# A change to a kernel

A Trainium2 kernel in raw Bass. Each change is traced through the code before it is run; then its result is given, and at the end why.

## The inputs

From the reference program:

~~~python
D_MODEL = 1024
BATCH = 1
SEQ = 128
DEPTH = 1
DEC_BATCH = 1
DEC_SEQ = 512
PAST_LEN = 128
GRID_W = 64
N_BRANCH = 4
BRANCH_WIDTH = D_MODEL // 4
FT_GROUPS = 4
FT_GROUP = BRANCH_WIDTH // FT_GROUPS
RW_HEAD = 64
RW_HEADS = BRANCH_WIDTH // RW_HEAD
RW_LORA_W = 32
RW_LORA_A = 32
RW_LORA_G = 64
RW_GN_EPS = 64e-5
GLA_HEADS = 4
GLA_DV = BRANCH_WIDTH // GLA_HEADS
GLA_DK = GLA_DV // 2
GLA_KEY_WIDTH = GLA_HEADS * GLA_DK
GLA_RANK = 16
GLA_TAU = 16.0
GLA_CHUNK = 64
CONV_W = 3
N_EXPERTS = 64
EXPERT_FF = 256
SHARED_FF = 256
TOP_K = 8
N_GROUPS = 8
TOPK_GROUPS = 4
ROUTED_SCALE = 2.5
MOE_BLOCK = 128
NORM_EPS = 1e-6
IN_SIZES = (BRANCH_WIDTH,
            BRANCH_WIDTH, BRANCH_WIDTH, BRANCH_WIDTH,
            2 * RW_LORA_W, 2 * RW_LORA_A, RW_LORA_G,
            GLA_KEY_WIDTH, GLA_KEY_WIDTH, BRANCH_WIDTH,
            2 * GLA_RANK, BRANCH_WIDTH,
            BRANCH_WIDTH, BRANCH_WIDTH, BRANCH_WIDTH,
            N_BRANCH * D_MODEL)
~~~

The reference program's inputs, by name, type and shape:

~~~text
x_prompt: float32 [1, 128, 1024]
x_sample: float32 [1, 512, 1024]
state_rwkv: float32 [1, 1, 2, 4, 64, 64]
state_gla: float32 [1, 1, 2, 4, 32, 64]
c: float32 [1, 1024]
c_ctx: float32 [1024]
w_mod: float32 [1, 1024, 6144]
b_mod: float32 [1, 6144]
g_norm_mix: float32 [1, 1024]
g_norm_ffn: float32 [1, 1024]
w_in: float32 [1, 1024, 6880]
rw_w0: float32 [1, 2, 256]
rw_w_up: float32 [1, 2, 32, 256]
rw_a0: float32 [1, 2, 256]
rw_a_up: float32 [1, 2, 32, 256]
rw_g_up: float32 [1, 64, 256]
rw_k_k: float32 [1, 256]
rw_k_a: float32 [1, 256]
rw_r_k: float32 [1, 4, 64]
rw_ln_w: float32 [1, 256]
rw_ln_b: float32 [1, 256]
gla_a_up: float32 [1, 2, 16, 128]
gla_a_b: float32 [1, 2, 128]
gla_norm: float32 [1, 256]
conv_w: float32 [1, 3, 256]
w_branch: float32 [1, 4, 256, 1024]
w_out: float32 [1, 1024, 1024]
w_router: float32 [1, 1024, 64]
b_router: float32 [1, 64]
we_gate: float32 [1, 64, 1024, 256]
we_up: float32 [1, 64, 1024, 256]
we_down: float32 [1, 64, 256, 1024]
ws_gate: float32 [1, 1024, 256]
ws_up: float32 [1, 1024, 256]
ws_down: float32 [1, 256, 1024]
g_final: float32 [1024]
~~~

## The kernel

This version passes the check below. Parts that the changes do not touch are left out, as marked.

~~~python
from contextlib import ExitStack
import numpy as np
import concourse.bass as bass
from concourse import mybir
F32, U32, I32 = mybir.dt.float32, mybir.dt.uint32, mybir.dt.int32
ALU = mybir.AluOpType
ACT = mybir.ActivationFunctionType
AX = mybir.AxisListType
P = 128
D = 1024
KD = D // P
T_LAT, T_CTX = 512, 128
T = T_LAT + T_CTX
NT = T // P
# ... lines 15 to 28 left out
(IDENT, HEADS, LT, GT, LE, GE, LEV_F, LEV_B) = (0, 1, 2, 3, 4, 5, 6, 13)
(ONES, GBLK, C_END) = (20, 21, 23)
# ... lines 31 to 36 left out
    def link(self, ins):
        ins.then_inc(self.sem, 1)
        self.k += 1
        self.eng.wait_ge(self.sem, self.base + self.k)
    def laps(self, n, per):
        return _Laps(self, n, per)
class _Laps:
    def __init__(self, chain, n, per):
        self.chain, self.n, self.per = chain, n, per
    def __enter__(self):
        c = self.chain
        self.start = c.k
        self.fori = c.eng.Fori(0, self.n)
# ... lines 50 to 83 left out
def norm_and_project(nc, m):
# ... lines 85 to 87 left out
    with Tools(nc, "norm_and_project") as a:
# ... lines 89 to 116 left out
        with nc.Block() as block:
            @block.sync
            def _(sp):
# ... lines 120 to 127 left out
                sp.dma_start(m.const[:, 0:P], m.constants[:, 0:P]).then_inc(ident_in, 16)
# ... lines 129 to 139 left out
                sp.dma_start(flat(rows[:]), m.b_mod[:, 2 * D:6 * D].to_broadcast([2, 4 * D])).then_inc(rows_in, 16)
                sp.dma_start(g_row[:], m.g_norm_ffn.to_broadcast([2, D])).then_inc(rows_in, 16)
                sp.dma_start(m.const[:, P:], m.constants[:, P:]).then_inc(const_in, 16)
# ... lines 143 to 179 left out
            def _(dve):
# ... lines 181 to 188 left out
                dve.tensor_reduce(sel[:], m.const[:, 0:P].rearrange("p (j g) -> p g j", j=GROUPS)[:, 0:2, :], AX.X, ALU.add
                                  ).then_inc(sel_ok, 1)
                for t in range(NT):
# ... lines 192 to 195 left out
                    ch.link(dve.reciprocal(rstd[:, t:t + 1], rms[:, t:t + 1]))
# ... lines 197 to 204 left out
                over_groups = lambda ap: ap.unsqueeze(2).to_broadcast([P, KD, 2])
# ... lines 206 to 235 left out
            def _(pe):
# ... lines 237 to 271 left out
                for t in range(NT):
# ... lines 273 to 275 left out
                    for k in range(KD):
                        mm = pe.transpose(ps[:, t % 2, k * P:(k + 1) * P], xn[:, t % 2, k::KD], m.const[:, 0:P])
# ... lines 278 to 361 left out
def head_sum(pe, m, ps, src):
    for c in range(2):
        for lo, hi in ((0, 512), (512, T)):
            mm = pe.matmul(ps[:, c, lo:hi], m.const[:, HEADS * P:(HEADS + 1) * P], src[:, c, lo:hi],
                           start=True, stop=True)
    return mm
def project_and_prepare(nc, m, r):
    C0 = -float(np.exp(-0.5))
    KK_AT, ZW, ZA, GATE_AT, BONUS_AT = (10, 0), ((10, 1), (12, 1)), ((11, 0), (13, 0)), (17, 0), (17, 1)
    with Tools(nc, "rwkv_prepare") as a:
# ... lines 372 to 387 left out
        with nc.Block() as block:
# ... lines 389 to 454 left out
            def _(dve):
# ... lines 456 to 463 left out
                ch.link(dve.reciprocal(rec[:], rec[:]))
                ch.link(dve.tensor_mul(kk[:], kk[:], rec[:]))
                for d in range(2):
# ... lines 467 to 471 left out
                    for c in range(2):
                        mid = half[:, c, :].unsqueeze(2).to_broadcast([P, NQ, CHUNK])
# ... lines 474 to 555 left out
def rwkv_scan(nc, m, r):
# ... lines 557 to 563 left out
    with Tools(nc, "rwkv_scan") as a:
# ... lines 565 to 583 left out
        mask = lambda n: masks[:, n, :].unsqueeze(1).to_broadcast([P, 4, C])
        asks = lambda n: masks[:, n, :].bitcast(U32).unsqueeze(1).to_broadcast([P, 4, C])
# ... lines 586 to 593 left out
        with nc.Block() as block:
# ... lines 595 to 612 left out
            def _(pool):
                pool.memset(kept[:], 0.0).then_inc(zeroed, 1)
                pool.wait_ge(masks_in, 16)
                def identity(s):
                    for d in range(2):
                        if s >= 2:
                            pool.wait_ge(U_mm[d], 2 * (s - 1))
                        pool.tensor_copy(XX[d][:, s % 2].rearrange("p k n t -> p (k n) t"),
                                         masks[:, IDENT64, :].unsqueeze(1).to_broadcast([P, 8, C])).then_inc(eye[d], 1)
# ... lines 622 to 634 left out
            def _(pe):
                ident = lambda par: m.const[rows(par), C * par:C * par + C]
# ... lines 637 to 871 left out
            def _(dve):
                def gates(d, n):
                    i = min(chunk(d, n), chunk(d, n + 1))
                    return step[d][:, :, i:i + 1].to_broadcast([P, 2, C])
                def mid(d, n):
                    q = chunk(d, n)
                    return r.mid[d][:, :, q:q + 1].to_broadcast([P, 2, C])
# ... lines 879 to 899 left out
                def grow_state(n, d):
# ... lines 901 to 915 left out
                    elif n + 1 < 2 * NT:
# ... lines 917 to 963 left out
def gla_and_merge(nc, m):
# ... lines 965 to 969 left out
    cs = lambda n: m.const[:, n * P:(n + 1) * P]
# ... lines 971 to 978 left out
    with Tools(nc, "gla_and_merge") as a:
# ... lines 980 to 1006 left out
        wide = ps[:, 4:8, :].rearrange("p (c k) n -> p c (k n)", c=2)
# ... lines 1008 to 1020 left out
        with nc.Block() as block:
            @block.sync
            def _(sp):
# ... lines 1024 to 1031 left out
                def define(r, n):
                    sp.dma_start(unused[:, r:r + n, :], m.const[:, 0:D].unsqueeze(1).to_broadcast([P, n, D])
# ... lines 1034 to 1091 left out
            def _(pe):
# ... lines 1093 to 1151 left out
                for j in range(2 * NF):
                    half_tile(j // 2, j % 2)
                    if j == 0:
                        pe.wait_ge(y_ready, 1)
                        head_sum(pe, m, wide, y).then_inc(y_mm, 1)
                    if j == 1:
                        pe.wait_ge(y_ready, 2)
                        head_sum(pe, m, wide, y2).then_inc(y_mm, 1)
                    if j == 2:
                        pe.wait_ge(up_in, 32)
                        pe.wait_ge(y_ready, 3)
                        for d in range(2):
                            at = slice(GA + 32 * d, GA + 32 * d + 16)
                            for lo, hi in ((0, 512), (512, T)):
                                mm = pe.matmul(wide[:, d, lo:hi], up[at, :], pr[at, GDGA, lo:hi], start=True, stop=True)
                        mm.then_inc(up_mm, 1)
                    if j == 3:
                        pe.wait_ge(x_out, 2)
                        for t in range(NT):
                            for c in range(2):
                                mm = pe.transpose(work[:, (2 * t + c) * P:(2 * t + c + 1) * P],
                                                  pr[:, GV + c, t * P:(t + 1) * P], m.const[:, 0:P])
# ... lines 1174 to 1176 left out
                    if j == TURN_AT:
                        pe.wait_ge(prods, 2)
                        pe.wait_ge(copied, NR)
                        for d in range(2):
                            for t in range(NT):
                                mm = pe.transpose(work[:, (NT * d + t) * P:(NT * d + t + 1) * P],
                                                  kd[:, d, t * P:(t + 1) * P], m.const[:, 0:P])
# ... lines 1184 to 1187 left out
                    if j == NORM_AT:
                        pe.wait_ge(o_ready, 1)
                        head_sum(pe, m, wide, o2).then_inc(o_sum, 1)
            @block.scalar
            def _(act):
# ... lines 1193 to 1222 left out
                for d in range(2):
                    act.activation(x[d], wide[:, d, 0:T], ACT.Identity, bias=m.vec[:, GAB + d:GAB + d + 1]
# ... lines 1225 to 1254 left out
            def _(dve):
                ch = Chain(dve, dve_chain)
                mask = m.const[:, GBLK * P:(GBLK + 2) * P]
# ... lines 1258 to 1264 left out
                def gates(d):
# ... lines 1266 to 1271 left out
                    whole = tiles(b)[:, :, P - 1:P].to_broadcast([P, NT, P])
# ... lines 1273 to 1283 left out
                def start(n):
# ... lines 1285 to 1290 left out
                    dve.tensor_sub(diff[n % BUF].rearrange("p (n w) -> p n w", w=2 * w), c,
                                   c[:, :, at:at + 1].to_broadcast([P, T // (2 * w), 2 * w])).then_inc(from_mid, 1)
# ... lines 1293 to 1307 left out
                def copy(n):
# ... lines 1309 to 1313 left out
                    for d in dirs:
                        hold = asks(cs(IDENT if li is None else (LEV_F, LEV_B)[d] + li).bitcast(U32), n)
                        c = dve.copy_predicated(
                            asks(flat(sc[d][:]), n).rearrange("p (t n) w -> p t n w", t=NT * H),
                            hold.unsqueeze(1).to_broadcast([P, NT * H, HP // w, w]),
# ... lines 1319 to 1338 left out
                ch.link(dve.scalar_tensor_tensor(out=y, in0=wide[:, :, 0:T], scalar=-1.0 / 64, in1=y, op0=ALU.mult,
# ... lines 1340 to 1343 left out
                dve.tensor_scalar(y2, wide[:, :, 0:T], 1.0 / 64, 64e-5, ALU.mult, ALU.add).then_inc(y_ready, 1)
                dve.wait_ge(y_rms, 1)
                ch.link(dve.reciprocal(y2, y2))
# ... lines 1347 to 1359 left out
                for j in range(ROUND_AT, 2 * NF):
# ... lines 1361 to 1388 left out
                    if j == NORM_AT:
                        dve.wait_ge(o_sum, 1)
                        dve.tensor_scalar(o2, wide[:, :, 0:T], 1.0 / 64, EPS, ALU.mult, ALU.add).then_inc(o_ready, 1)
                    if j == NORM_AT + 1:
                        dve.wait_ge(o_rms, 1)
                        ch.link(dve.reciprocal(o2, o2))
# ... lines 1395 to 1401 left out
                        ch.link(dve.tensor_add(to, to, part[:, (NF - 1) % 2, :]))
N_EXP, N_GRP, TOP_K, TOP_G, FF = 64, 8, 8, 4, 256
STRIP, PARTS = 32, T // 32
QUADS = N_EXP // 4
MIN_BLOCKS, MAX_BLOCKS, MAX_ROUNDS = T * TOP_K // P, 174, 44
IDX_BLOCKS = MAX_BLOCKS + 2
LARGE, SMALL = (6, 4, 4, 2), (4, 3, 3, 2)
ROUND_LARGE, ROUND_SMALL = sum(LARGE) // 4, sum(SMALL) // 4
TAB = 8
(V_EXPERT, V_DONE) = (0, 4)
COUNTS = (N_LARGE, N_SMALL, LAP_SMALL, N_LAPS, LAST_LAP, N_ROUNDS) = range(6)
(C_IOTA, C_P, C_TOK, C_REV, C_REV_P, C_LANE, C_LIMIT, C_EVEN, C_TURN, C_J, C_EDGE, C_EDGE_MORE, C_SIZE, C_SIZE_MORE,
 C_TURN_SIZE, C_DONE, C_FIRST, C_FIRST_MORE, C_CAP, C_LAST) = np.cumsum(
    [0, 64, 1, NT, 64, 1, 3, 4 * 64, 8, 3, 4, 3, 3, 3, 3, 3, 4, 64, 64, 64]).tolist()
def group(t):
    return 0 if t == CTX else 1
class Room:
    def __init__(self, *regions):
        self.regions, self.used = regions, [0] * len(regions)
    def take(self, shape, dt=F32):
        n = int(np.prod(shape[1:]))
        at = next(i for i, r in enumerate(self.regions) if self.used[i] + n <= r.shape[1])
        ap = self.regions[at][:, self.used[at]:self.used[at] + n]
        self.used[at] += n
        ap = ap if dt == F32 else ap.bitcast(dt)
        names = "abc"[:len(shape) - 1]
        sizes = dict(zip(names, shape[1:]))
        return ap.rearrange(f"p ({' '.join(names)}) -> p {' '.join(names)}", **sizes)
SLOTS, GU, DN = 4, KD * 2 * FF, 2 * D
SHARED = SLOTS - 1
def place_experts(m):
    gu, dn = m.slots[:, 0:SLOTS * GU], m.slots[:, SLOTS * GU:]
    m.w_gu = gu.rearrange("p (s j c k n) -> p s j c k n", s=SLOTS, j=2, c=2, k=KD // 2)
    m.w_dn = dn.rearrange("p (s k n) -> p s k n", s=SLOTS, k=2)
    free = flat(m.w_out_sb)
    part = lambda at, n: free[:, at:at + n]
    pairs = lambda ap: ap.rearrange("p (b f) -> p b f", b=2)
    m.exp_y, m.exp_xg = pairs(part(0, 2 * D)), pairs(part(2 * D, 2 * D))
    m.exp_xT = part(4 * D, 2 * D).rearrange("p (b k t) -> p b k t", b=2, k=KD)
    m.exp_sg, m.exp_hs, m.exp_hsT = (pairs(part(6 * D + 2 * FF * n, 2 * FF)) for n in range(3))
    m.wide = part(6 * D + 6 * FF, 4 * P).rearrange("p (j e) -> p j e", e=N_EXP)
    beyond = flat(m.proj[:])[:, KD * D + NT * D:]
# ... lines 1444 to 1449 stand in the diff
    m.shared_sg, m.shared_hs, m.shared_hsT = part(0, FF), pairs(part(FF, 2 * FF)), pairs(part(3 * FF, 2 * FF))
    m.list_f = part(5 * FF, 4 * P).rearrange("p (g q j) -> p g q j", g=4, q=4)
    m.list_u = part(5 * FF + 4 * P, P).bitcast(U32)
def output_and_route(nc, m):
    with Tools(nc, "output_and_route") as a:
        w_out = m.w_out_sb
        room = Room(m.slots[:, 0:3 * GU], m.slots[:, SLOTS * GU:SLOTS * GU + 3 * DN])
        w_r = room.take([P, KD, N_EXP])
        mod = room.take([P, 2, 3, D])
        sq = room.take([P, D])
        h2, h2_quarters = room.take([P, 2, D]), room.take([P, 2, D])
        h2T = [m.merged[:, :, t * P:(t + 1) * P] for t in range(NT)]
        ss, rms = room.take([P, NT]), room.take([P, NT])
# ... lines 1463 to 1469 stand in the diff
        idx_u, idx_g, eq_g = room.take([P, 8], U32), room.take([P, 8]), room.take([P, TOP_G, N_GRP])
        e8, idx_e = room.take([P, 8]), m.idx_e
        eq = room.take([P, NT, TOP_K, N_EXP])
        wide = room.take([P, TOP_K, N_EXP])
# ... lines 1474 to 1480 stand in the diff
        over, above = room.take([P, 4, N_EXP]), room.take([P, 4, QUADS])
        limits, even, half = room.take([P, 1]), room.take([P, QUADS // 2]), room.take([P, 1])
        large, rounds, blocks, ends = (room.take([P, QUADS]), room.take([P, QUADS]), room.take([P, QUADS]),
                                       room.take([P, 3, QUADS]))
        past, past_end, quad, start, inside, large3 = (room.take([P, 3, QUADS]), room.take([P, 3, QUADS]), *(
            room.take([P, 3]) for n in range(4)))
        turns, turn, strip, edge, edges = (room.take([P, 2, 3]), room.take([P, 2]), room.take([P, 2, 4]), room.take([P, 2, 3]),
                                           room.take([P, 2, 4, 3]))
        size, size_turn, slot = room.take([P, 2, 3]), room.take([P, 2, 3]), room.take([P, 3, 4])
        rank, found = room.take([P, 3, 4]), room.take([P, 3, 4])
        at_rank = flat(eq)[:, 0:12 * N_EXP].rearrange("p (r e) -> p r e", r=12)
        before_round, done4, scal = room.take([P, 1]), room.take([P, 4]), room.take([P, len(COUNTS)])
        begin, first, of_expert, diag2 = (room.take([P, QUADS]), room.take([P, 4, QUADS]), room.take([P, 2]),
                                          room.take([P, 2, N_EXP]))
        list_row8 = room.take([P, 2, 4])
        tab = room.take([P, TAB], I32)
        ps_mix, ps_t, ps_r = a.ps("ps_mix", [P, D]), a.ps("ps_t2", [P, D]), a.ps("ps_r", [P, 512])
        ps_gu, ps_y = a.ps("ps_gu", [P, 2 * FF]), a.ps("ps_y", [P, D])
        (w_in, r_in, mix_mm, mix_out, sq_ok, ms_ok, rms_ok, h2_ok, h2_store, turned, h2T_ok, r_mm, r_out, gu_mm, sig_ok,
         hs_ok, hs_turned, hsT_ok, y_mm, y_out, m_ok, pos_mm, pos_ok, zeroed, list_zero, addr_ok, scattered, cnt_mm,
         tab_ok, tab_store, tab_in, e_chain, quarters_ok, move_ok, move_mm, row_ok, row_mm) = a.sems(*(f"e_{n}" for n in (
            "w_in", "r_in", "mix_mm", "mix_out", "sq_ok", "ms_ok", "rms_ok", "h2_ok", "h2_store", "turned", "h2T_ok", "r_mm",
            "r_out", "gu_mm", "sig_ok", "hs_ok", "hs_turned", "hsT_ok", "y_mm", "y_out", "m_ok", "pos_mm", "pos_ok",
            "zeroed", "list_zero", "addr_ok", "scattered", "cnt_mm", "tab_ok", "tab_store", "tab_in", "chain",
            "quarters_ok", "move_ok", "move_mm", "row_ok", "row_mm")))
        list_rows, list_in = a.sems("e_list_rows", "e_list_in")
        iota_e, iota_p = rc[:, C_IOTA:C_IOTA + N_EXP], rc[:, C_P:C_P + 1]
        given = lambda at, n: rc[:, at:at + n]
        ident, ones, before = (m.const[:, n * P:(n + 1) * P] for n in (IDENT, ONES, LT))
        row = lambda ap, n: ap.unsqueeze(1).to_broadcast([P, n, ap.shape[1]])
        with nc.Block() as block:
            @block.sync
            def _(sp):
                for i, g in enumerate((0, 1)):
                    for j, r in enumerate((2, 3, 4)):
                        sp.dma_start(mod[:, g, j, :], m.mod_dram[g, r:r + 1, :].to_broadcast([P, D])
                                     ).then_inc(w_in, 16)
                sp.dma_start(w_r[:], m.w_router[0].rearrange("(p k) n -> p k n", k=KD)).then_inc(r_in, 16)
                sp.dma_start(bias[:], m.b_router.to_broadcast([P, N_EXP])).then_inc(r_in, 16)
                sp.dma_start(rc[:], m.route_constants).then_inc(r_in, 16)
                for c, ap in enumerate((m.ws_gate, m.ws_up)):
                    sp.dma_start(m.w_gu[:, SHARED, :, c].rearrange("p j k n -> p j (k n)"),
# ... lines 1523 to 1532 left out
                sp.dma_start(m.table[:], m.tab_dram.rearrange("b c -> (b c)").unsqueeze(0)).then_inc(tab_in, 16)
# ... lines 1534 to 1536 left out
            def _(pool):
# ... lines 1538 to 1548 left out
                def scatter(t):
                    pool.wait_ge(addr_ok, t + 1)
                    for j in range(TOP_K):
# ... lines 1552 to 1562 left out
                pool.wait_ge(scattered, 16 * NT * TOP_K)
# ... lines 1564 to 1643 left out
            def _(act):
# ... lines 1645 to 1665 left out
                for t in range(NT):
# ... lines 1667 to 1671 left out
                    act.activation(score[:, t, :], ps_r[:, 0:N_EXP], ACT.Sigmoid).then_inc(r_out, 1)
# ... lines 1673 to 1678 left out
            def _(dve):
# ... lines 1680 to 1686 left out
                    ch.link(dve.tensor_mul(h2[:, t % 2, :], ps_mix[:], mod[:, g, 0, :]))
                    dve.tensor_add(m.x[:, t, :], m.x[:, t, :], h2[:, t % 2, :]).then_inc(mix_out, 1)
                def norm(t):
                    g = group(t)
                    dve.wait_ge(sq_ok, t + 1)
                    dve.tensor_scalar(ss[:, t:t + 1], ss[:, t:t + 1], 1.0 / D, EPS, ALU.mult, ALU.add
                                      ).then_inc(ms_ok, 1)
                    dve.wait_ge(rms_ok, t + 1)
                    ch.link(dve.reciprocal(rms[:, t:t + 1], rms[:, t:t + 1]))
                    ch.link(dve.scalar_tensor_tensor(out=h2[:, t % 2, :], in0=m.x[:, t, :], scalar=rms[:, t:t + 1],
                                                     in1=mod[:, g, 2, :], op0=ALU.mult, op1=ALU.mult))
                    dve.tensor_add(h2[:, t % 2, :], h2[:, t % 2, :], mod[:, g, 1, :]).then_inc(h2_ok, 1)
                def silu(t):
                    dve.wait_ge(sig_ok, t + 1)
                    if t >= 2:
                        dve.wait_ge(hs_turned, t - 1)
                    ch.link(dve.tensor_mul(hs[:, t % 2, :], sg[:], ps_gu[:, 0:FF]))
                    dve.tensor_mul(hs[:, t % 2, :], hs[:, t % 2, :], ps_gu[:, FF:]).then_inc(hs_ok, 1)
                def choose(t):
                    dve.wait_ge(r_out, t + 1)
                    ch.link(dve.tensor_add(sel[:], score[:, t, :], bias[:]))
                    for g in range(N_GRP):
                        s = dve.max(top[:, g, :], sel[:, g * 8:(g + 1) * 8])
                    ch.link(s)
                    ch.link(dve.tensor_add(gs[:], top[:, :, 0], top[:, :, 1]))
                    ch.link(dve.max(g8[:], gs[:]))
                    ch.link(dve.max_index(idx_u[:], g8[:], gs[:]))
                    ch.link(dve.tensor_copy(idx_g[:], idx_u[:]))
                    ch.link(dve.tensor_tensor(eq_g[:], iota_e[:, 0:N_GRP].unsqueeze(1).to_broadcast([P, TOP_G, N_GRP]),
                                              idx_g[:, 0:TOP_G].unsqueeze(2).to_broadcast([P, TOP_G, N_GRP]),
                                              ALU.is_equal))
                    ch.link(dve.tensor_reduce(gm[:], eq_g[:].rearrange("p j g -> p g j"), AX.X, ALU.add))
                    ch.link(dve.tensor_scalar(pen[:], gm[:], 1.0, 1e30, ALU.subtract, ALU.mult))
                    members = lambda ap: ap.rearrange("p (g e) -> p g e", e=8)
                    of_group = lambda ap: ap.unsqueeze(2).to_broadcast([P, N_GRP, 8])
                    ch.link(dve.tensor_mul(members(selm[:]), members(sel[:]), of_group(gm[:])))
                    ch.link(dve.tensor_add(members(selm[:]), members(selm[:]), of_group(pen[:])))
                    ch.link(dve.max(e8[:], selm[:]))
                    ch.link(dve.max_index(idx_u[:], e8[:], selm[:]))
                    ch.link(dve.tensor_copy(idx_e[:, t, :], idx_u[:]))
                    ch.link(dve.tensor_tensor(eq[:, t], row(iota_e, TOP_K),
                                              idx_e[:, t, :].unsqueeze(2).to_broadcast([P, TOP_K, N_EXP]),
# ... lines 1729 to 1739 stand in the diff
                    dve.wait_ge(pos_ok, t + 1)
                    ch.link(dve.tensor_mul(wide[:], eq[:, t], row(pos_in[:], TOP_K)))
                    ch.link(dve.tensor_reduce(pos8[:, t, :], wide[:], AX.X, ALU.add))
                    ch.link(dve.scalar_tensor_tensor(out=addr[:, t, :], in0=idx_e[:, t, :], scalar=float(T),
                                                     in1=pos8[:, t, :], op0=ALU.mult, op1=ALU.add))
                    dve.tensor_copy(addr_u[:, t, :], addr[:, t, :]).then_inc(addr_ok, 1)
                dve.wait_ge(w_in, 16 * 6)
                residual(0)
                norm(0)
                dve.wait_ge(r_in, 16 * 6)
                ch.link(dve.tensor_copy(tok_u[:], rc[:, C_TOK:C_TOK + NT]))
                residual(1)
                norm(1)
                for t in range(NT):
                    if t + 2 < NT:
                        residual(t + 2)
                    if t >= 1:
                        places(t - 1)
                    if t + 2 < NT:
                        norm(t + 2)
                    elif t + 2 == NT:
                        silu(0)
                    choose(t)
                places(NT - 1)
                silu(1)
                dve.wait_ge(cnt_mm, 1)
                ch.link(dve.tensor_copy(cnt[:], ps_r[:, 0:N_EXP]))
                ch.link(dve.scalar_tensor_tensor(out=key[:], in0=cnt[:], scalar=float(N_EXP), in1=given(C_REV, N_EXP),
                                                 op0=ALU.mult, op1=ALU.add))
                ch.link(dve.tensor_mul(tmp[:], cnt[:], ident[:, 0:N_EXP]))
                ch.link(dve.tensor_reduce(cnt_p[:], tmp[:], AX.X, ALU.add))
                ch.link(dve.scalar_tensor_tensor(out=key_p[:], in0=cnt_p[:], scalar=float(N_EXP), in1=given(C_REV_P, 1),
                                                 op0=ALU.mult, op1=ALU.add))
                ch.link(dve.tensor_scalar(hit[:], key[:], key_p[:], None, ALU.is_gt))
                ch.link(dve.tensor_reduce(rank_p[:], hit[:], AX.X, ALU.add))
                ch.link(dve.tensor_scalar(hit[:], iota_e, rank_p[:], None, ALU.is_equal))
                ch.link(dve.tensor_scalar(moved[:, 0, :], hit[:], cnt_p[:], None, ALU.mult))
                dve.tensor_scalar(moved[:, 1, :], hit[:], iota_p, None, ALU.mult).then_inc(move_ok, 1)
                dve.wait_ge(move_mm, 1)
                ch.link(dve.tensor_copy(flat(by_rank), ps_r[:, 0:2 * N_EXP]))
                by = lambda ap, *shape: ap.to_broadcast([P, *shape])
                ch.link(dve.tensor_tensor(over[:], by(by_rank[:, 0:1, :], 4, N_EXP),
                                          given(C_LIMIT, 4 * N_EXP).rearrange("p (r e) -> p r e", r=4), ALU.is_gt))
                ch.link(dve.tensor_reduce(above[:], over[:].rearrange("p r (j g) -> p r g j", j=4), AX.X, ALU.max))
                ch.link(dve.tensor_reduce(limits[:], above[:, 0, :], AX.X, ALU.add))
                ch.link(dve.tensor_scalar(even[:], given(C_EVEN, QUADS // 2), limits[:], None, ALU.is_lt))
                ch.link(dve.tensor_reduce(half[:], even[:], AX.X, ALU.add))
                ch.link(dve.tensor_scalar(half[:], half[:], 1.0, None, ALU.max))
                ch.link(dve.tensor_scalar(large[:], given(C_IOTA, QUADS), 0.5, half[:], ALU.mult, ALU.is_lt))
                ch.link(dve.tensor_reduce(rounds[:], above[:, 1:4, :].rearrange("p r g -> p g r"), AX.X, ALU.add))
# ... lines 1790 to 1792 left out
                for lane, of in enumerate((blocks, blocks, rounds)):
                    ch.link(dve.tensor_tensor_scan(ends[:, lane, :], ones[:, 0:QUADS], of[:], 0.0, ALU.mult, ALU.add))
                ch.link(dve.tensor_tensor(past[:], ends[:], by(given(C_LANE, 3).unsqueeze(2), 3, QUADS), ALU.is_le))
                ch.link(dve.tensor_reduce(quad[:], past[:], AX.X, ALU.add))
                ch.link(dve.tensor_mul(past_end[:], past[:], ends[:]))
                ch.link(dve.tensor_reduce(start[:], past_end[:], AX.X, ALU.max))
                ch.link(dve.tensor_sub(inside[:], given(C_LANE, 3), start[:]))
                ch.link(dve.tensor_scalar(large3[:], quad[:], 0.5, half[:], ALU.mult, ALU.is_lt))
                ch.link(dve.tensor_tensor(turns[:], by(inside[:, 0:2].unsqueeze(2), 2, 3),
                                          by(given(C_TURN, 3).unsqueeze(1), 2, 3), ALU.is_ge))
                ch.link(dve.tensor_reduce(turn[:], turns[:], AX.X, ALU.add))
                ch.link(dve.scalar_tensor_tensor(out=inside[:, 0:2], in0=turn[:], scalar=-float(ROUND_LARGE), in1=inside[:, 0:2],
                                                 op0=ALU.mult, op1=ALU.add))
                ch.link(dve.scalar_tensor_tensor(out=strip[:], in0=by(inside[:, 0:2].unsqueeze(2), 2, 4), scalar=4.0,
                                                 in1=by(given(C_J, 4).unsqueeze(1), 2, 4), op0=ALU.mult, op1=ALU.add))
                wider = by(large3[:, 0:2].unsqueeze(2), 2, 3)
                ch.link(dve.tensor_mul(edge[:], wider, by(given(C_EDGE_MORE, 3).unsqueeze(1), 2, 3)))
                ch.link(dve.tensor_add(edge[:], edge[:], by(given(C_EDGE, 3).unsqueeze(1), 2, 3)))
                ch.link(dve.tensor_tensor(edges[:], by(strip[:].unsqueeze(3), 2, 4, 3), by(edge[:].unsqueeze(2), 2, 4, 3),
                                          ALU.is_ge))
                ch.link(dve.tensor_reduce(slot[:, 0:2, :], edges[:], AX.X, ALU.add))
                ch.link(dve.tensor_copy(slot[:, 2, :], given(C_J, 4)))
                ch.link(dve.scalar_tensor_tensor(out=rank[:], in0=slot[:], scalar=float(QUADS), in1=by(quad[:].unsqueeze(2), 3, 4),
                                                 op0=ALU.mult, op1=ALU.add))
                ch.link(dve.tensor_tensor(at_rank[:], row(iota_e, 12), by(flat(rank).unsqueeze(2), 12, N_EXP), ALU.is_equal))
                ch.link(dve.tensor_mul(at_rank[:], at_rank[:], row(by_rank[:, 1, :], 12)))
                ch.link(dve.tensor_reduce(flat(found), at_rank[:], AX.X, ALU.add))
                ch.link(dve.tensor_mul(size[:], wider, by(given(C_SIZE_MORE, 3).unsqueeze(1), 2, 3)))
                ch.link(dve.tensor_add(size[:], size[:], by(given(C_SIZE, 3).unsqueeze(1), 2, 3)))
                ch.link(dve.tensor_mul(size_turn[:], by(turn[:].unsqueeze(2), 2, 3), by(given(C_TURN_SIZE, 3).unsqueeze(1), 2, 3)))
                ch.link(dve.tensor_sub(size[:], size_turn[:], size[:]))
                ch.link(dve.tensor_mul(edges[:], edges[:], by(size[:].unsqueeze(2), 2, 4, 3)))
                ch.link(dve.tensor_reduce(list_row8[:], edges[:], AX.X, ALU.add))
                ch.link(dve.tensor_add(list_row8[:], list_row8[:], strip[:]))
                ch.link(dve.scalar_tensor_tensor(out=list_row8[:], in0=by(turn[:].unsqueeze(2), 2, 4), scalar=float(LARGE[0]),
# ... lines 1828 to 1833 left out
                ch.link(dve.tensor_reduce(before_round[:], past[:, 2, :], AX.X, ALU.max))
# ... lines 1835 to 1854 left out
                ch.link(dve.tensor_mul(first[:], by(large[:].unsqueeze(1), 4, QUADS), by_slot(C_FIRST_MORE)))
                ch.link(dve.tensor_add(first[:], first[:], by_slot(C_FIRST)))
                ch.link(dve.scalar_tensor_tensor(out=first[:], in0=by(begin[:].unsqueeze(1), 4, QUADS), scalar=4.0, in1=first[:],
                                                 op0=ALU.mult, op1=ALU.add))
                for n, of in enumerate((flat(first), given(C_CAP, N_EXP))):
                    ch.link(dve.tensor_mul(tmp[:], of, hit[:]))
                    ch.link(dve.tensor_reduce(of_expert[:, n:n + 1], tmp[:], AX.X, ALU.add))
# ... lines 1862 to 1868 left out
                ch.link(dve.tensor_copy(m.iota_e, iota_e))
# ... lines 1870 to 1872 left out
                ch.link(dve.tensor_copy(m.list_f, m.list_u.rearrange("p (g j) -> p g j", g=4).unsqueeze(2).to_broadcast(
                    [P, 4, 4, P // 4])))
def combine(a, m, ps, rows_ready):
    RING, ON_PE, LAPS = TOP_K, 5, 2
    room = Room(m.slots)
# ... lines 1878 to 1887 left out
    def on_sync(sp):
        for g in range(2):
            sp.dma_start(gate[:, g, :], m.mod_dram[g, 5:6, :].to_broadcast([P, D])).then_inc(vec_in, 16)
        sp.dma_start(gf[:], m.g_final.unsqueeze(0).to_broadcast([P, D])).then_inc(vec_in, 16)
# ... lines 1892 to 1898 left out
    def on_gpsimd(pool):
        rows_ready(pool)
        for n in range(NT * TOP_K):
            t, j = n // TOP_K, order[n % TOP_K]
            if t >= LAPS and j < ON_PE:
                pool.wait_ge(used, (t - LAPS) * ON_PE + j + 1)
            elif t >= LAPS:
                pool.wait_ge(added, (t - LAPS) * (TOP_K - ON_PE) + j - ON_PE + 1)
# ... lines 1907 to 1927 left out
    def on_vector(dve):
        rows_ready(dve)
        ch = Chain(dve, chain)
        def diagonals(t):
            dve.tensor_mul(diag[:, t % 2], m.const[:, 0:P].unsqueeze(1).to_broadcast([P, ON_PE, P]),
                           m.weight[:, t, 0:ON_PE].unsqueeze(2).to_broadcast([P, ON_PE, P])).then_inc(diag_ok, 1)
# ... lines 1934 to 1936 left out
        for t in range(NT):
            acc = m.acc[:, t, :]
            for j in range(ON_PE, TOP_K):
                dve.wait_ge(got[t % LAPS][j], 16 * (t // LAPS + 1))
                dve.scalar_tensor_tensor(out=acc, in0=rows[:, t % LAPS, j, :], scalar=m.weight[:, t, j:j + 1],
                                         in1=acc, op0=ALU.mult, op1=ALU.add).then_inc(added, 1)
                dve.wait_ge(added, t * (TOP_K - ON_PE) + j - ON_PE + 1)
# ... lines 1944 to 1954 left out
            ch.link(dve.reciprocal(rms[:, t:t + 1], rms[:, t:t + 1]))
# ... lines 1956 to 1960 left out
def experts(nc, m):
    Q = 4
    with Tools(nc, "experts") as a:
# ... lines 1964 to 1978 left out
        ident = m.const[:, 0:P]
        pool_done, list_turn, list_ok = a.sems("b_pool_done", "b_list_turn", "b_list_ok")
        list2_in, list2_ok, list2_turn, y_chain = a.sems("b_list2_in", "b_list2_ok", "b_list2_turn", "b_y_chain")
        pos8, at_row, at_cap, turns3 = m.pos8, *(a.sb(n, [P, NT, TOP_K]) for n in ("at_row", "at_cap", "turns3"))
# ... lines 1983 to 1985 left out
        def entry(eng, row, c, low, top):
            return eng.value_load(m.table[0:1, bass.ds(TAB * row + c, 1)], min_val=low, max_val=top)
# ... lines 1988 to 1994 left out
        with nc.Block() as block:
            @block.sync
            def _(sp):
                total = laps(sp)
                of = lambda ap, e: ap[0][bass.ds(e, 1)]
# ... lines 2000 to 2003 left out
                def load_gu(e, s):
                    for c, ap in enumerate((m.we_gate, m.we_up)):
                        sp.dma_start(w_gu[:, s, :, c].rearrange("p j k n -> p j (k n)"),
                                     of(ap, e).rearrange("a (p j k) n -> p (a j) (k n)", j=2, k=KD // 2)
                                     ).then_inc(gu_in[s], 16)
                def load_dn(e, s):
                    down = of(m.we_down, e).rearrange("a (k p) n -> k p (a n)", p=P)
# ... lines 2011 to 2038 left out
                with sp.Fori(2, n) as v:
# ... lines 2040 to 2050 left out
            def _(pool):
# ... lines 2052 to 2086 left out
                with pool.Fori(2, n) as i:
# ... lines 2088 to 2099 left out
            def _(pe):
# ... lines 2101 to 2181 left out
                with pe.Fori(0, n_large) as i:
                    rounds(LARGE, 1, 2 * i, i)
                with pe.Fori(0, n_small) as i:
# ... lines 2185 to 2187 left out
            def _(act):
# ... lines 2189 to 2192 left out
                def copy_y(b, i):
                    act.wait_ge(y_mm, 4 * i + 2 * b + 2)
                    act.wait_ge(y_store[b], 16 * i)
                    act.activation(y[:, b, 512:D], ps_y[:, 512:D], ACT.Copy).then_inc(y_half_ok[1][b], 1)
# ... lines 2197 to 2199 left out
                def lap(i):
                    gate(0, i)
                    copy_y(1, i - 1)
                    copy_hs(0, i)
                    gate(1, i)
                    copy_y(0, i)
# ... lines 2206 to 2223 left out
                gate(1, 0)
                copy_y(0, 0)
                copy_hs(1, 0)
                lap(1)
                with act.Fori(2, n) as i:
                    lap(i)
                copy_y(1, last_lap(act))
                sum_scalar(act)
            @block.vector
            def _(dve):
                n = laps(dve)
                dve.wait_ge(list_turn, 1)
                dve.tensor_scalar(idx_all[:, 0:P, :].rearrange("p r g -> p g r"),
                                  ps_gu[:, 0, :].rearrange("p (g r) -> p g r", g=Q),
                                  float(Q), m.vec[:, QUAD:QUAD + 1], ALU.mult, ALU.add).then_inc(list_ok, 1)
                def turn_x(b, i):
                    dve.wait_ge(gathered[b], 16 * Q * i + 16 * Q)
                    dve.wait_ge(gu_mm, 2 * i + b - 1)
                    dve.transpose(xT[:, b].rearrange("p k (g j) -> p k g j", g=Q),
                                  xg[:, b, :].rearrange("p (g k i) -> p k g i", g=Q, k=KD)).then_inc(xT_ok[b], 1)
                def swish(b, i):
                    dve.wait_ge(sig_ok[b], i + 1)
                    dve.wait_ge(hs_turned[b], i)
                    dve.tensor_mul(hs[:, b, :], sg[:, b, :], ps_gu[:, b, 0:FF]).then_inc(mul_ok[b], 1)
                    dve.wait_ge(mul_ok[b], i + 1)
                    dve.tensor_mul(hs[:, b, :], hs[:, b, :], ps_gu[:, b, FF:]).then_inc(hs_ok[b], 1)
                def copy_y(b, i):
                    dve.wait_ge(y_mm, 4 * i + 2 * b + 1)
                    dve.wait_ge(y_store[b], 16 * i)
                    dve.tensor_copy(y[:, b, 0:512], ps_y[:, 0:512]).then_inc(y_half_ok[0][b], 1)
                def lap(i):
                    swish(0, i)
                    copy_y(1, i - 1)
                    turn_x(0, i + 1)
                    swish(1, i)
                    copy_y(0, i)
                    turn_x(1, i + 1)
                ch = Chain(dve, y_chain)
                row = lambda ap: ap.unsqueeze(1).to_broadcast([P, TOP_K, N_EXP])
                def rows_of(t):
                    ch.link(dve.tensor_tensor(m.wide, row(m.iota_e), m.idx_e[:, t, :].unsqueeze(2).to_broadcast(
                        [P, TOP_K, N_EXP]), ALU.is_equal))
# ... lines 2266 to 2271 stand in the diff
                    for r in (2, 3):
                        ch.link(dve.scalar_tensor_tensor(out=m.product[:, 0:NT, 0:TOP_K], in0=at_cap[:], scalar=float(r), in1=pos8,
                                                         op0=ALU.mult, op1=ALU.is_le))
                        ch.link(dve.tensor_add(turns3[:], turns3[:], m.product[:, 0:NT, 0:TOP_K]))
                    ch.link(dve.scalar_tensor_tensor(out=at_cap[:], in0=at_cap[:], scalar=float(ROUND_LARGE * P), in1=turns3[:],
                                                     op0=ALU.subtract, op1=ALU.mult))
                    ch.link(dve.tensor_sub(at_row[:], at_row[:], at_cap[:]))
                    dve.tensor_copy(m.y_row[:], at_row[:]).then_inc(y_rows_ok, 1)
                for t in (3, 4):
                    dve.wait_ge(s_sig, t - 2)
                    if t == 4:
                        dve.wait_ge(s_turned, 1)
                    dve.tensor_mul(m.shared_hs[:, t % 2, :], m.shared_sg, ps_sgu[:, 0, :]).then_inc(s_mul, 1)
                    dve.wait_ge(s_mul, t - 2)
                    dve.tensor_mul(m.shared_hs[:, t % 2, :], m.shared_hs[:, t % 2, :], ps_sgu[:, 1, :]).then_inc(s_hs_ok, 1)
                for b in range(2):
                    dve.wait_ge(gathered[b], 16 * Q)
                    dve.transpose(xT[:, b].rearrange("p k (g j) -> p k g j", g=Q),
                                  xg[:, b, :].rearrange("p (g k i) -> p k g i", g=Q, k=KD)).then_inc(xT_ok[b], 1)
                dve.wait_ge(list2_in, 64)
                dve.tensor_copy(m.list_f, m.list_u.rearrange("p (g j) -> p g j", g=4).unsqueeze(2).to_broadcast(
                    [P, 4, 4, P // 4])).then_inc(list2_ok, 1)
                dve.wait_ge(list2_turn, 1)
# ... lines 2295 to 2324 stand in the diff
                sum_vector(dve)
def trunk_kernel(nc, dram):
    m = Stage()
    m.cond, m.lora, m.vectors, m.w_mix = (
        dram["cond"], dram["lora"], dram["vectors"], dram["w_mix"])
    m.w_merge, m.constants, m.route_constants, m.dft_channel = (
        dram["w_merge"], dram["constants"], dram["route_constants"], dram["dft_channel"])
    m.dft_lat, m.dft_ctx, m.x_prompt, m.x_sample = (
        dram["dft_lat"], dram["dft_ctx"], dram["x_prompt"], dram["x_sample"])
    m.state_rwkv, m.state_gla, m.w_mod, m.b_mod = (
        dram["state_rwkv"], dram["state_gla"], dram["w_mod"], dram["b_mod"])
    m.g_norm_mix, m.g_norm_ffn, m.rw_g_up, m.gla_a_up = (
        dram["g_norm_mix"], dram["g_norm_ffn"], dram["rw_g_up"], dram["gla_a_up"])
    m.w_out, m.w_router, m.b_router, m.we_gate = (
        dram["w_out"], dram["w_router"], dram["b_router"], dram["we_gate"])
    m.we_up, m.we_down, m.ws_gate, m.ws_up = (
        dram["we_up"], dram["we_down"], dram["ws_gate"], dram["ws_up"])
    m.ws_down, m.g_final, m.y_prompt, m.y_sample = (
        dram["ws_down"], dram["g_final"], dram["y_prompt"], dram["y_sample"])
    m.rwkv_masks = dram["rwkv_masks"]
    m.new_rwkv, m.new_gla = (
        dram["new_rwkv"], dram["new_gla"])
    scratch = lambda name, shape, dt=F32: nc.dram_tensor(name, shape, dt, kind="Internal").ap()
    m.mod_dram = scratch("mod_dram", [2, 6, D])
    m.hT_dram = scratch("hT_dram", [P, KD, T])
    m.h2_dram = scratch("h2_dram", [T, D])
    m.list_dram = scratch("list_dram", [N_EXP * T, 1], U32)
    m.tab_dram = scratch("tab_dram", [MAX_ROUNDS, TAB], I32)
    m.y_dram = scratch("y_dram", [MAX_BLOCKS * P, D])
    with Tools(nc, "trunk_kernel") as whole:
        m.const = whole.sb("const", [P, C_END * P])
        m.vec = whole.sb("vec", [P, N_VEC])
        m.zero = whole.sb("zero", [P, 1])
        with ExitStack() as branch_life:
            m.proj = branch_life.enter_context(nc.sbuf_tensor("proj", [P, N_MIX, T], F32, side="right"))
            m.branch_life, m.front = branch_life, ExitStack()
            m.hT = m.front.enter_context(nc.sbuf_tensor("hT", [P, KD, T], F32, side="right"))
            m.w_ring = m.front.enter_context(nc.sbuf_tensor("w_tiles", [P, MIX_RING, KD * P], F32, side="right"))
            norm_and_project(nc, m)
            m.merge_life = ExitStack()
            rwkv(nc, m)
            m.merged = whole.sb("merged", [P, KD, T])
# ... lines 2367 to 2372 left out
            m.weight = whole.sb("weight", [P, NT, TOP_K])
            m.y_row = whole.sb("y_row", [P, NT, TOP_K], U32)
# ... lines 2375 to 2377 left out
            m.extra = whole.sb("extra", [P, 704 + NT * TOP_K])
# ... lines 2379 to 2409 left out
    ch = np.kron(np.eye(2), one)
# ... lines 2411 to 2436 left out
def route_constants():
    p = np.arange(P)[:, None]
    row = lambda *v: np.broadcast_to(np.array(v), (P, len(v)))
# ... lines 2440 to 2443 left out
    out = np.concatenate([row(*range(N_EXP)), p, p + P * np.arange(NT)[None], row(*range(N_EXP - 1, -1, -1)), N_EXP - 1 - p,
                          p, p + P, p, row(*limits), row(*range(0, QUADS, 2)),
                          row(*(ROUND_LARGE * r for r in (1, 2, 3))), row(0, 1, 2, 3),
                          row(*ends(small)), row(*(ends(large) - ends(small))),
                          row(*small[:-1]), row(*(large - small)[:-1]), row(*np.diff(large)),
                          row(*-(-np.cumsum(small) // 4)), row(*each(starts(small))), row(*each(starts(large) - starts(small))),
                          row(*each(large))], axis=1).astype(np.float32)
# ... lines 2451 to 2475 left out
~~~

## The check

Each version is built for the chip and then run in the instruction-level simulator with its race detector on. The run must end, and the outputs must be finite and agree with the reference within bounds. A version can fail by a data race, a semaphore race, a deadlock, NaN or inf, wrong values, a read of memory that it has not written, or a refusal by the build. The simulator fills memory that was never written with NaN and refuses most reads of bytes that still belong to an earlier tile. The race detector takes semaphore waits and drains, with what follows from them, as order. Queue order serves between TensorE's matmuls and transposes, except in the row-tile case below; on another engine it does not order a compute instruction's write after an earlier compute instruction's read, whatever the distance. It also counts as data races, when nothing orders them, two engines on one PSUM bank and 32-partition quadrant, reads included; two matmuls from different row tiles of one tiling mode into one bank and quadrant; and two Pool instructions in which different Q7 cores both read or both write the same 16 partitions, the cores being counted from each operand's start partition. A wait on an engine's compute instruction covers its earlier compute instructions. Most reads of SBUF or PSUM bytes last written under another tensor's name are refused, padding included.

## Change 1, to the kernel above

~~~diff
--- before.py
+++ after.py
@@ -1444,6 +1444,9 @@
     m.idx_all = beyond[:, 0:4 * IDX_BLOCKS].bitcast(U32).rearrange("p (r g) -> p r g", g=4)
     m.pos8 = beyond[:, 4 * IDX_BLOCKS:4 * IDX_BLOCKS + NT * TOP_K].rearrange("p (t j) -> p t j", t=NT)
     extra = m.extra[:]
+    levels = m.const[:, LEV_F * P:ONES * P]
+    m.score = levels[:, 0:NT * N_EXP].rearrange("p (t e) -> p t e", t=NT)
+    m.wsum = levels[:, NT * N_EXP:NT * N_EXP + 1]
     m.product = extra[:, 0:TOP_K * N_EXP].rearrange("p (j e) -> p j e", e=N_EXP)
     m.iota_e, m.first_cap = extra[:, 512:512 + N_EXP], extra[:, 576:576 + 2 * N_EXP].rearrange("p (c e) -> p c e", c=2)
     m.idx_e = extra[:, 704:704 + NT * TOP_K].rearrange("p (t j) -> p t j", t=NT)
@@ -1463,7 +1466,7 @@
         sg, hs, hsT = m.shared_sg, m.shared_hs, m.shared_hsT
         bias = room.take([P, N_EXP])
         rc = room.take([P, C_LAST])
-        score = room.take([P, NT, N_EXP])
+        score = m.score
         sel, selm, chosen = room.take([P, N_EXP]), room.take([P, N_EXP]), room.take([P, NT, N_EXP])
         top, gs, g8, gm, pen = (room.take(s) for n, s in (("top", [P, N_GRP, 8]), ("gs", [P, 8]), ("g8", [P, 8]),
                                                        ("gm", [P, 8]), ("pen", [P, 8])))
@@ -1474,7 +1477,6 @@
         pos_in, pos8, addr = room.take([P, N_EXP]), m.pos8, room.take([P, NT, 8])
         addr_u, tok_u = room.take([P, NT, 8], U32), room.take([P, NT], U32)
         no_token = room.take([P, N_EXP * T // P], U32)
-        wsum = room.take([P, 1])
         cnt, key, tmp, hit = (room.take([P, N_EXP]) for n in ("cnt", "key", "tmpe", "hit"))
         cnt_p, key_p, rank_p = (room.take([P, 1]) for n in range(3))
         moved, by_rank = room.take([P, 2, N_EXP]), room.take([P, 2, N_EXP])
@@ -1729,11 +1731,6 @@
                                               ALU.is_equal))
                     dve.tensor_reduce(chosen[:, t, :], eq[:, t].rearrange("p j e -> p e j"), AX.X, ALU.add
                                       ).then_inc(m_ok, 1)
-                    ch.link(dve.tensor_mul(wide[:], eq[:, t], row(score[:, t, :], TOP_K)))
-                    ch.link(dve.tensor_reduce(m.weight[:, t, :], wide[:], AX.X, ALU.add))
-                    ch.link(dve.tensor_reduce(wsum[:], m.weight[:, t, :], AX.X, ALU.add))
-                    ch.link(dve.reciprocal(wsum[:], wsum[:]))
-                    ch.link(dve.tensor_scalar(m.weight[:, t, :], m.weight[:, t, :], wsum[:], 2.5, ALU.mult, ALU.mult))
                 def places(t):
                     dve.wait_ge(pos_mm, t + 1)
                     dve.tensor_copy(pos_in[:], ps_r[:, 128:128 + N_EXP]).then_inc(pos_ok, 1)
@@ -2266,6 +2263,14 @@
                     for n, to in enumerate((at_row, at_cap)):
                         ch.link(dve.tensor_mul(m.product, m.wide, row(m.first_cap[:, n, :])))
                         ch.link(dve.tensor_reduce(to[:, t, :], m.product, AX.X, ALU.add))
+                def weights_of(t):
+                    ch.link(dve.tensor_tensor(m.wide, row(m.iota_e), m.idx_e[:, t, :].unsqueeze(2).to_broadcast(
+                        [P, TOP_K, N_EXP]), ALU.is_equal))
+                    ch.link(dve.tensor_mul(m.product, m.wide, row(m.score[:, t, :])))
+                    ch.link(dve.tensor_reduce(m.weight[:, t, :], m.product, AX.X, ALU.add))
+                    ch.link(dve.tensor_reduce(m.wsum, m.weight[:, t, :], AX.X, ALU.add))
+                    ch.link(dve.reciprocal(m.wsum, m.wsum))
+                    ch.link(dve.tensor_scalar(m.weight[:, t, :], m.weight[:, t, :], m.wsum, 2.5, ALU.mult, ALU.mult))
                 def rows_done():
                     ch.link(dve.tensor_add(at_row[:], at_row[:], pos8))
                     ch.link(dve.tensor_tensor(turns3[:], at_cap[:], pos8, ALU.is_le))
@@ -2295,30 +2300,19 @@
                 ch.link(dve.tensor_scalar(idx_all[:, P:IDX_BLOCKS, :].rearrange("p r g -> p g r"),
                                           ps_sgu[:].rearrange("p a (b r) -> p (a b) r", b=2)[:, :, 0:HALF2],
                                           float(Q), m.vec[:, QUAD:QUAD + 1], ALU.mult, ALU.add))
-                swish(0, 0)
-                rows_of(0)
-                turn_x(0, 1)
-                swish(1, 0)
-                copy_y(0, 0)
-                rows_of(1)
-                turn_x(1, 1)
-                swish(0, 1)
-                copy_y(1, 0)
-                rows_of(2)
-                turn_x(0, 2)
-                swish(1, 1)
-                copy_y(0, 1)
-                rows_of(3)
-                turn_x(1, 2)
-                swish(0, 2)
-                copy_y(1, 1)
-                rows_of(4)
-                turn_x(0, 3)
-                swish(1, 2)
-                copy_y(0, 2)
-                rows_done()
-                turn_x(1, 3)
-                with dve.Fori(3, n) as i:
+                for blk in range(12):
+                    b, i = blk % 2, blk // 2
+                    swish(b, i)
+                    if blk:
+                        copy_y(1 - b, i - 1 + b)
+                    if blk < NT:
+                        rows_of(blk)
+                    elif blk == NT:
+                        rows_done()
+                    elif blk <= 2 * NT:
+                        weights_of(blk - NT - 1)
+                    turn_x(b, i + 1)
+                with dve.Fori(6, n) as i:
                     lap(i)
                 last = last_lap(dve)
                 copy_y(1, last)
~~~

### Trace

1. Hunks in order.
 - `place_experts`: `m.score` and `m.wsum` become views of `m.const`, columns from `LEV_F * P` = 768.
 - `output_and_route`, two hunks: `score = m.score`, and `wsum` is no longer taken from `room`.
 - `choose`: five chained DVE instructions that formed `m.weight` go.
 - `experts`: `weights_of(t)` is added, on `m.wide`, `m.product`, `m.iota_e`, `m.idx_e`, `m.score`, `m.weight` and `m.wsum`.
 - DVE lap prologue: a Python loop of 12 block steps, then `dve.Fori(6, n)` in place of `dve.Fori(3, n)`.

2. Bounds of the views. `levels` is columns 768 to 2560 of `const`, 1792 wide. `m.score` takes 5*64 = 320, so 768 to 1088; `m.wsum` is column 1088. Both lie inside. The rearrange "p (t e)" with t=5 gives [P, 5, 64], the shape that `room.take([P, NT, N_EXP])` gave. The bytes are fp32 in a tensor allocated by `whole`, so they live through `experts`, and they keep the name `const` for write and read.

3. Who else reads columns 768 to 1089 after the first score write? In `output_and_route` the views are `ident, ones, before`, for IDENT 0, ONES 20 and LT 2: columns 0-127, 2560-2687 and 256-383. `experts` uses `m.const[:, 0:P]`, and so does `combine`. `HEADS` is block 1 and `GBLK` is blocks 21 and 22. None touches blocks 6 to 8.

4. Earlier readers: `gla_and_merge` reads the level blocks on DVE in `copy(n)` with `hold = asks(cs(... (LEV_F, LEV_B)[d] + li)...)`. Could the ACT write `act.activation(score[:, t, :], ...)` overtake that? The score follows the router product of PE, which is made from the normalised rows; DVE raises `h2_ok` for those in `norm(t)`, later in its queue than every `copy_predicated`. A wait on an engine's compute instruction covers its earlier compute instructions, so the path DVE to PE to ACT orders it, whatever the end of a Block adds. The PE and ACT waits on that path are partly left out.

5. A second earlier reader is a DMA: `sp.dma_start(unused[:, r:r + n, :], m.const[:, 0:D].unsqueeze(1)...`. Its source is columns 0 to 1023, which overlaps score columns 768 to 1023. In the old version nothing overwrote them. The Trainium skill's DMA page says that only the full completion count shows a DMA is finished. The increment and its wait are in left-out lines. The call is defined inside the gla stage, whose semaphores come from that stage's `Tools`. If `unused` is an area filled so that later reads find defined data, later writes to it need that completion too. No printed line shows the wait missing; this stays the open risk. The copied values are finite in either case.

6. Room layout. Dropping 320 + 1 columns moves later `take` results earlier in `m.slots`. Every tile is still a slice by `used`, and total use falls. Elements are 4 bytes, so alignment holds. All the `take` results come from this same allocator, so no overlap appears among them.

7. `choose` after the cut. Its last instruction is `dve.tensor_reduce(chosen[:, t, :], eq[:, t]...).then_inc(m_ok, 1)`, without a link. Did the removed links protect anything? `chosen` is handed on through `m_ok`. Its input `eq[:, t]` was linked when written. The next writer of `eq` memory is `at_rank`, over the first 768 columns (t=0 and half of t=1), far behind many `ch.link` waits, each of which covers earlier DVE work. `wide` is now written first in `places(t)` by a linked `tensor_mul`, then read by a linked reduce. No wait anywhere names the removed instructions, except the chain, which counts its own links. So this cut leaves no unordered pair.

8. Does ACT still hand the score over to DVE? `choose` opens with `dve.wait_ge(r_out, t + 1)` for t = 0 to 4, and each activation increments `r_out`. So DVE has waited for all five score writes before its `experts` program starts. The read in `weights_of` is therefore ordered behind ACT by that wait.

9. Loop by hand. blk 0: `swish(0,0)`, `rows_of(0)`, `turn_x(0,1)`. blk 1: b=1, i=0: `swish(1,0)`, `copy_y(0, 0-1+1=0)`, `rows_of(1)`, `turn_x(1,1)`. blk 2: `swish(0,1)`, `copy_y(1,0)`, `rows_of(2)`, `turn_x(0,2)`. blk 5: `swish(1,2)`, `copy_y(0,2)`, `rows_done()`, `turn_x(1,3)`. These match the old listing one for one, so `y_rows_ok` is raised at the same place.

10. blk 6: `swish(0,3)`, `copy_y(1,2)`, `weights_of(0)`, `turn_x(0,4)`. blk 10: `swish(0,5)`, `copy_y(1,4)`, `weights_of(4)`, `turn_x(0,6)`. blk 11: `swish(1,5)`, `copy_y(0,5)`, no extra since 11 > 2*NT, `turn_x(1,6)`. Then `lap(6)`: `swish(0,6)`, `copy_y(1,5)`, `turn_x(0,7)`. The sequence is what `lap(3)`, `lap(4)`, `lap(5)` issued. No wait value shifts, and no new cycle can form.

11. Can `n` be under 6? `MIN_BLOCKS` is 640*8/128 = 40, two blocks a lap, so about 20 laps at least. Six fixed laps fit.

12. `weights_of` line by line. `m.wide` is columns 7680 to 8191 of the freed `w_out_sb`, past `exp_hsT`, which ends at 7680. `m.product` is `extra` 0 to 511, `m.iota_e` 512 to 575 and `m.idx_e` 704 to 743. `idx_e` is filled by `choose`, `iota_e` by the linked copy at the end of routing. `rows_of` reads the same views, and nothing printed rewrites them. The broadcasts are [P, 8, 64], the reductions [P, 8] and [P, 1]; all operands are fp32 SBUF from partition 0. Every instruction is linked, so `m.wsum` passes safely into `reciprocal` and then into the scalar operand, which the skill's Vector page says needs a semaphore on the same engine.

13. Against `rows_done`: its last use of `m.product` is a linked `tensor_add`, so `weights_of(0)` may write it. The unlinked `tensor_copy(m.y_row[:], at_row[:])` touches neither tile.

14. Readers of `m.weight`: the printed ones are `diagonals` and the `scalar=m.weight[...]` multiply, both on DVE in `combine`. `sum_vector(dve)` follows the laps, and the last `tensor_scalar` is linked. The arithmetic is that of the removed lines, with the same mask equality and the factor 2.5, so the values should match.

15. Weighing: one-hot, score, normalisation and lap order all hold. The riskiest new access is the ACT write into `const` columns 768 to 1087, closed towards DVE by the `h2_ok` path and towards the later read by `dve.wait_ge(r_out, t + 1)`. What remains is the unseen wait of the `define` DMA. The forecast is a pass.

Verdict before the run: it passes the check (chance of passing: 85 in 100).

### Result

The version passed the check. It also gave the right result on a Trainium2 chip.

## Why change 1 passed

A near version read memory that it had not written, or went out of bounds:

~~~text
RuntimeError: Attempt to read data for sbuf tensor at_row_7814 (id: 108) accessed memory that's potentially conflicting with
  - hT_back (line 959, 
~~~

From that version to this one:

~~~diff
--- before.py
+++ after.py
@@ -2301,5 +2301,4 @@
                                           ps_sgu[:].rearrange("p a (b r) -> p (a b) r", b=2)[:, :, 0:HALF2],
                                           float(Q), m.vec[:, QUAD:QUAD + 1], ALU.mult, ALU.add))
-                meanwhile = [lambda t=t: of(t) for t in range(NT) for of in (rows_of, weights_of)] + [rows_done]
                 for blk in range(12):
                     b, i = blk % 2, blk // 2
@@ -2307,6 +2306,10 @@
                     if blk:
                         copy_y(1 - b, i - 1 + b)
-                    if meanwhile:
-                        meanwhile.pop(0)()
+                    if blk < NT:
+                        rows_of(blk)
+                    elif blk == NT:
+                        rows_done()
+                    elif blk <= 2 * NT:
+                        weights_of(blk - NT - 1)
                     turn_x(b, i + 1)
                 with dve.Fori(6, n) as i:
~~~

The easiest break is in `rows_done()`, which reads all of `at_row` and `at_cap`. Only `rows_of(t)` fills them, through `dve.tensor_reduce(to[:, t, :], m.product, AX.X, ALU.add)`. In this version `if blk < NT: rows_of(blk)` calls it for blocks 0 to 4, and `elif blk == NT: rows_done()` comes at block 5, so all five slices are written first. `weights_of` follows at blocks 6 to 10.

The near version built `[lambda t=t: of(t) for t in range(NT) for of in (rows_of, weights_of)]`. Each lambda binds `t` by default argument, but looks up `of` when called, after the comprehension ended with `of` as `weights_of`. All ten entries therefore ran `weights_of`, each `t` twice, and `rows_of` never ran. The eleventh entry, at block 10, was `rows_done`, whose first line reads `at_row`. Its bytes still belonged to an earlier tensor, and the message names exactly that: a read of `at_row` conflicting with `hT_back`.

The deciding rule is Python's late binding, from the code; the refusal comes from the check's rule on bytes last written under another name.

The trace in hindsight. Step 9 decided it: it listed `rows_of(0)`, `rows_of(1)`, `rows_of(2)` and `rows_done()` at block 5, matching the old order. It did not say outright that `at_row` is thereby fully written. The recounts hold: 768 to 1087 for the score, 1088 for `m.wsum`, 7680 to 8191 for `m.wide`.

Step 5 rested on left-out lines for the `define` DMA; the pass settles that doubt for the simulator's race detector. Steps 4 and 11 also leaned on left-out lines, for the PE and ACT waits and for what `laps(dve)` returns. The right result on the chip covers that run.

To carry over. When hand-unrolled calls become a list of lambdas or a loop, expand which function each entry really calls, noting names that are bound late, and check that every slice a later whole-tile read needs has been written before it.
